# A change to a kernel

A Trainium2 kernel in raw Bass. Each change is traced through the code before it is run; then its result is given, and at the end why.

## The inputs

From the reference program:

~~~python
D_MODEL = 1024
BATCH = 1
SEQ = 256
DEPTH = 2
GRID_W = 64
CTX_LEN = 256
ATT_HEADS = 8
ATT_KV_HEADS = 2
ATT_HEAD_DIM = 64
ATT_GROUP = ATT_HEADS // ATT_KV_HEADS
WINDOW = 128
ATT_BLOCK = 128
ATT_SPAN = ATT_BLOCK + 2 * WINDOW
ROPE_THETA = 10000.0
ML_HEADS = 4
ML_QK_DIM = 64
ML_V_DIM = 128
ML_CHUNK = 64
ML_CONV = 5
GATE_CAP = 15.0
ATT_WIDTH = ATT_HEADS * ATT_HEAD_DIM
ATT_KV_WIDTH = ATT_KV_HEADS * ATT_HEAD_DIM
ML_QK_WIDTH = ML_HEADS * ML_QK_DIM
ML_WIDTH = ML_HEADS * ML_V_DIM
ML_GATES = 4 * ML_HEADS
MIX_WIDTH = ATT_WIDTH + ML_WIDTH
SPLIT_SIZES = (ATT_WIDTH, ATT_KV_WIDTH, ATT_KV_WIDTH, ML_QK_WIDTH, ML_QK_WIDTH, ML_WIDTH, ML_WIDTH, ML_GATES)
IN_WIDTH = ATT_WIDTH + 2 * ATT_KV_WIDTH + 2 * ML_QK_WIDTH + 2 * ML_WIDTH + ML_GATES
FFN_DIM = 2816
N_EXPERTS = 8
TOP_K = 2
EPS = 1e-6
HEAD_DIM = 64
N_MIX_HEADS = D_MODEL // HEAD_DIM
CONV_WIDTH = D_MODEL // 4
CONV_GROUPS = CONV_WIDTH // HEAD_DIM
RET_HEADS = (N_MIX_HEADS - CONV_GROUPS) // 2
def setup_inputs(seed=0):
    out = dict(first_inputs(seed))
    for name, value in second_inputs(seed + 1).items():
        if name != "x":
            out[name + "_2"] = value
    return out
def setup_inputs(seed=0):
    import zlib
    import numpy as np
    out = dict(_drawn_inputs(seed))
    spreads = {}
    factors = {'norm1_g': 3.488,
     'norm2_g': 3.143,
     'conv_b': 7.092,
     'attn_sink': 8.0,
     'g_att': 5.706,
     'g_ml': 7.583,
     'b_router': 8.0,
     'rel_bias_2': 5.198}
    for name, (base, spread) in spreads.items():
        noise = np.random.default_rng([zlib.crc32(name.encode()), seed]).standard_normal(out[name].shape)
        drawn = base * np.exp(spread * noise) if base else spread * noise
        out[name] = jnp.asarray(drawn.astype(out[name].dtype))
    for name, factor in factors.items():
        out[name] = (out[name] * factor).astype(out[name].dtype)
    return out
~~~

## The kernel

This version passes the check below. Parts that the changes do not touch are left out, as marked.

~~~python
import math
import numpy as np
import concourse.bass as bass
from concourse import mybir
from contextlib import ExitStack
F32 = mybir.dt.float32
F32R = mybir.dt.float32r
BF16 = mybir.dt.bfloat16
ALU = mybir.AluOpType
ACT = mybir.ActivationFunctionType
AX = mybir.AxisListType
RING = 4
# ... lines 13 to 31 left out
    at, out = 0, {}
# ... lines 33 to 42 left out
    at, out = 0, {}
# ... lines 44 to 88 left out
    eh = np.zeros((4, 4, 128))
    den = np.zeros((128, 4, 4))
    for h in range(4):
        eh[h, h] = 1
# ... lines 93 to 129 left out
    def up(self, *keys, free=()):
        self.n += 1
        for k in keys:
            self.value[k] = self.n
        for t in free:
            self.value["free", t] = self.n
        return self.sem, 1
# ... lines 137 to 139 left out
    def at(self, *key):
        if self.known:
            return self.sem, self.value[key]
        return self.sem, 0
    def now(self):
        return self.sem, self.n
class Lane:
    def __init__(self, e):
        self.e, self.seen = e, {}
    def wait_ge(self, sem, value):
        if self.seen.get(id(sem), 0) < value:
            self.seen[id(sem)] = value
            self.e.wait_ge(sem, value)
# ... lines 153 to 166 left out
def schedule():
# ... lines 168 to 177 left out
        groups = [range(k0, min(k0 + 8, nk)) for k0 in range(0, nk, 8)]
# ... lines 179 to 316 left out
    for l in range(2):
# ... lines 318 to 387 left out
            out.append(("evict2", ("d2", l, m)))
        out.append(("ahead", l, 1))
# ... lines 390 to 396 stand in the diff
    for st in steps:
        if st[0] == "sized":
# ... lines 399 to 401 left out
class Stream:
    def __init__(self, steps):
        self.at, self.plan, self.held, self.n = {}, [], [], 0
        self.unit, self.units, self.stage_of, self.first, self.last = {}, [], [], {}, []
        used = SLOT
        stage, stretch = None, 0
        for st in single(steps):
# ... lines 409 to 438 left out
def build(nc, np_cols, nc_cols):
    ctx = ExitStack()
    steps = schedule()
    W = Stream(steps)
    with ctx:
# ... lines 444 to 447 left out
        sums = Signal(sem("sums_done"))
        vec = Signal(sem("vector_done"))
        act = Signal(sem("scalar_done"))
        pool = Signal(sem("pool_done"))
# ... lines 452 to 471 left out
        CB = sb("constb", 384, BF16)
# ... lines 473 to 481 left out
        small = sb("small", 256)
        slots = sb("slots", 64)
        TOK = sb("tokens", 96)
# ... lines 485 to 488 left out
        CROW, JUNK, arena = share(("CROW", 2048, F32), ("JUNK", 2048, BF16), ("arena", 24432, F32))
# ... lines 490 to 508 left out
        def con(name, i=0, w=None, rows=128):
            o, full = clay[name]
            w = full if w is None else w
            o += i
            if o >= n_cs:
                return CD[0:rows, o - n_cs:o - n_cs + w]
            return CS[0:rows, o:o + w]
        def view(t, off, *dims):
            n = 1
            for d in dims:
                n *= d
            a = t[:, off:off + n]
            if len(dims) == 1:
                return a
            names = "abcd"[:len(dims)]
            return a.rearrange(f"p ({' '.join(names)}) -> p {' '.join(names)}",
                               **{names[i]: dims[i] for i in range(len(dims))})
# ... lines 526 to 534 left out
        IB, WM0, WM1 = CB[:, 0:128], CB[:, 128:256], CB[:, 256:384]
# ... lines 536 to 538 left out
        def MSV(l, name):
            return view(MS, 32 * l + (0 if name == "n1g" else 16), 8, 2)
        Q = view(arena, 0, 4, 512)
        KZ = view(arena, 2048, 4, 512)
        V_A = view(arena, 4096, 4, 128)
        OM = view(arena, 4608, 4, 512)
        QM = view(arena, 6656, 2, 512)
        KMZ = view(arena, 7680, 4, 512)
# ... lines 547 to 552 stand in the diff
        cv = view(arena, 14384, 4, 512)
        TMP1 = view(arena, 14384, 2, 512)
        MX = view(arena, 14864, 2, 512)
        KF = view(arena, 15408, 512)
        ON = view(arena, 15888, 512)
        WT = view(arena, 15888, 2, 512)
        GR = view(arena, 16656, 512)
        SQ1 = view(arena, 16384, 4, 512)
        SQN = view(arena, 0, 4, 512)
        SQA = view(arena, 18288, 4, 512)
        PB1 = view(arena, 18288, 4, 512)
        PT1 = view(arena, 20336, 4, 4, 128)
        AT = view(arena, 22384, 4, 512)
        SWR1 = view(arena, 0, 4, 512)
# ... lines 567 to 572 stand in the diff
        AS = view(AS0, 0, 2, 512)
        GSH, GSL = view(GSH0, 0, 2, 512), view(GSL0, 0, 2, 512)
# ... lines 575 to 597 left out
        RQ = view(arena2, 0, 3, 256)
# ... lines 599 to 612 left out
        TK = view(arena2, 14600, 3, 256)
# ... lines 614 to 622 left out
        def wap(piece, c=0, w=None):
            n, off, full = W.at[piece]
# ... lines 625 to 629 left out
        def unit(piece):
            u = W.unit[piece]
            stage = W.stage_of[u]
            i = (u - W.first[stage]) % UNITS
            w = W.at[piece][2]
            hi_, lo_ = UNIT_MEM[stage]
            return u, hi_[:, UNIT * i:UNIT * i + w], lo_[:, UNIT * i:UNIT * i + w]
# ... lines 637 to 660 stand in the diff
            b = order.pop(0)
            prior[tile] = holder.get(b)
# ... lines 663 to 665 left out
                if ("free", prior[tile]) in signal.value:
                    w.wait_ge(*signal.at("free", prior[tile]))
            return banks[bank[tile]]
        def take(w, tile):
            assign(tile)
            return cleared(w, tile)
        def give(*tiles):
            for t in tiles:
                order.append(bank[t])
        def psum(tile):
            return banks[bank.get(tile, 0)]
        def two_ways(e, w, signals, done, wide, body):
            seen, counts, begun = dict(w.seen), [s.n for s in signals], list(done)
            held = list(order), dict(bank), dict(holder)
# ... lines 680 to 691 left out
        def tensor_program(e):
            w = Lane(e)
            def mm(out, lhsT, rhs, start, stop):
                return e.matmul(out, lhsT, rhs, start=start, stop=stop, skip_group_check=True)
# ... lines 696 to 711 left out
            def moments(tile, nblk, nt, src):
                b = take(w, tile)
                for k in range(0, nblk, 2):
                    w.wait_ge(*pool.at("pair", tile, k))
                    for t in range(nt):
                        i = mm(b[:, t:t + 1], src(k)[:, 128 * t:128 * t + 128], con("one", 0, 1), k == 0 and t == 0,
                               k == nblk - 2)
                    i.then_inc(*sums.up(("moment", tile, k)))
                sums.note(tile)
                give(tile)
            def everywhere(tile, col, cols, offset=0, held=False, taken=False):
                b = psum(("wide", tile)) if taken else take(w, ("wide", tile))
                for n_, c in enumerate(cols):
                    o = offset + 128 * n_
                    i = mm(b[:, o:o + 128], TOK[:, col + c:col + c + 1].to_broadcast([128, 128]), con("I"), True, True)
                i.then_inc(*sums.up(("wide", tile)))
                if not held:
                    give(("wide", tile))
            def spread_root(tile, nt, fill=0):
                b = take(w, ("wide", tile))
                idle(b, fill)
                w.wait_ge(*act.at("root", tile))
# ... lines 734 to 753 left out
            def by_halves(st, tile, dst, hi, lo, ready):
                pieces = st[2]
                done = 0
                for n_, p in enumerate(pieces):
                    u, wh, wl = unit(p[0])
                    w.wait_ge(*lo_ready.at(u))
                    for j in range(len(p[3])):
# ... lines 761 to 763 left out
                        first, last_ = k == 0, n_ == len(pieces) - 1 and j == len(p[3]) - 1
# ... lines 765 to 769 left out
            def attend(l, i):
                tiles = tiles1(l)
                n_t = len(tiles)
                if i < n_t:
# ... lines 774 to 785 left out
                    if c:
                        lo = 384 if qb == 0 else 256
# ... lines 788 to 807 left out
                    tile = ("av", l, c, h // 2)
# ... lines 809 to 818 left out
                    op.then_inc(*sums.up(("values", l, j), *([tile] if qb else [])))
                    if qb:
                        give(tile)
            def beside(l, name):
                if name[0] == "g":
# ... lines 824 to 828 left out
                    mm(b[0:4, :], con("sel", 4 * gi, 4, 16), GR[0:16, :], True, True).then_inc(*sums.up(tile))
                    give(tile)
                elif name == "emt_mm":
                    b = take(w, ("emt", l))
                    w.wait_ge(*act.at("em", l))
# ... lines 834 to 837 left out
                    op.then_inc(*sums.up(("emt", l)))
                    give(("emt", l))
                elif name == "uc_mm":
                    b = take(w, ("uc", l))
                    w.wait_ge(*vec.at("u", l))
                    for d in range(2):
                        for s in range(4):
                            c0 = 16 * d + 4 * s
# ... lines 846 to 851 stand in the diff
                for k in ks:
                    p = (tile, k)
# ... lines 854 to 862 left out
            def conv_in(l):
                t0 = 256 * l
                tiles = [("cp", l, j) for j in range(4)]
# ... lines 866 to 894 left out
            def memory(l):
                t0 = 256 * l
                tbs = range(2 * l, 4)
                stat = ("stat", l, "att")
                def turned(h):
                    b = take(w, ("turned", l, h))
                    w.wait_ge(*vec.at("scaled1", l, h))
                    for t in tbs:
# ... lines 903 to 950 stand in the diff
                    join_part(l, m, range(4))
                    for h in ((0, 1), (2,), (), (3,))[m]:
                        turned(h)
            def route():
# ... lines 955 to 957 left out
                rows = take(w, ("logit rows",))
# ... lines 959 to 961 left out
                m.then_inc(*sums.up(("logit rows",)))
# ... lines 963 to 978 left out
                tri, ones = con("tri"), con("one")
# ... lines 980 to 987 left out
            def pick(e_):
# ... lines 989 to 991 left out
                for d in range(8):
                    dst = bs[d // 2][:, 256 * (d % 2):256 * (d % 2) + 256]
# ... lines 994 to 1008 left out
            def up_unit(st, wide):
# ... lines 1010 to 1023 left out
                for sbk in ((1, 0) if wide else (0,)):
                    dst = psum(("ab", e_, j, 2 * w_i + sbk))[:, 0:cw_]
# ... lines 1026 to 1191 left out
                    tile = ("stat", 0, "n1g")
# ... lines 1193 to 1299 left out
                    tile = ("vm", l, part, tb)
# ... lines 1301 to 1394 left out
                    tile = ("stat", "second")
# ... lines 1396 to 1445 left out
        def scalar_program(e):
# ... lines 1447 to 1449 left out
            def copy(out, in_):
                return e.copy(out, in_)
            def apply(out, in_, func, bias=0.0, scale=1.0):
                return e.activation(out, in_, func, bias=bias, scale=scale)
# ... lines 1454 to 1462 left out
            def squares(tile, src, SQ, n, nblk, ready, before=None, bufs=4):
                for k in range(nblk):
                    w.wait_ge(*ready(k))
                    if k >= bufs:
                        w.wait_ge(*sums.at("moment", tile, k // 2 * 2 - bufs))
                    elif before is not None:
                        w.wait_ge(*before)
                    apply(SQ[:, k % bufs, 0:n], src(k), ACT.Square).then_inc(*act.up(("square", tile, k)))
# ... lines 1471 to 1476 left out
            def root(tile, nt):
                w.wait_ge(*vec.at("recip", tile))
                apply(TOK[:, 0:nt], TOK[:, 0:nt], ACT.Sqrt).then_inc(*act.up(("root", tile)))
# ... lines 1480 to 1492 left out
            def attend(l, i):
                tiles = tiles1(l)
# ... lines 1495 to 1515 left out
            def beside(l, name):
                t0 = 256 * l
                lf = LF[0:4, :, :]
                if name == "convs":
                    for j in range(4):
                        s0 = 0 if (j >= 2 or t0 == 0) else 1
                        lo = 256 * s0
                        bias = par(f"cb{l}", j)
                        w.wait_ge(*vec.at("conv", l, j))
                        if j < 2:
                            apply(QM[:, j, lo:512], cv[:, j, lo:512], ACT.Silu, bias=bias).then_inc(*act.up(("convs", l)))
                        else:
                            w.wait_ge(*pool.at("clear", l, 1))
                            for r in (0, 64):
                                h = 2 * (j - 2) + r // 64
                                apply(KMZ[r:r + 64, h, :], cv[r:r + 64, j, :], ACT.Silu,
                                      bias=bias[r:r + 64, :]).then_inc(*act.up(("convs", l)))
# ... lines 1533 to 1535 left out
                elif name == "lf_exp":
                    w.wait_ge(*act.at("g", l, 3))
                    apply(lf, lf, ACT.Exp, scale=-1.0).then_inc(*act.up(("lf_exp", l)))
                elif name == "lf_ln":
                    w.wait_ge(*act.at("lf_exp", l))
                    apply(lf, lf, ACT.Ln, bias=1.0).then_inc(*act.up(("lf_ln", l)))
# ... lines 1542 to 1547 stand in the diff
                def first_of(h):
                    g = 2 * h
                    w.wait_ge(*vec.at("den", l, g))
                    for t in range(2 * l, 4):
                        tile = ("num", l, g, t // 2)
                        apply(NT[:, t, 128 * h:128 * h + 128], psum(tile)[:, 129 * (t % 2):129 * (t % 2) + 128], ACT.Identity,
                              scale=DEN[:, g, t:t + 1]).then_inc(*act.up(("first", l, h), free=[tile]))
                def square_of(h):
                    w.wait_ge(*vec.at("both", l, h))
                    if h >= 2:
                        w.wait_ge(*act.at("hs", l, h - 2))
                    for t in range(2 * l, 4):
                        e.activation(HS[:, h % 2, 128 * t:128 * t + 128], NT[:, t, 128 * h:128 * h + 128], ACT.Square, bias=0.0,
                                     scale=1.0, accum_out=HRT[:, h, t:t + 1]).then_inc(*act.up(("hs", l, h)))
                def root_of(h0, h1):
# ... lines 1563 to 1594 stand in the diff
            def halves(wide, fn):
                if wide:
# ... lines 1597 to 1711 left out
                        tile = ("stat", 1, "n1g")
# ... lines 1713 to 1770 left out
                    tile = ("stat", 0, "n2g")
# ... lines 1772 to 1809 left out
                    tile = ("stat", 1, "n2g")
# ... lines 1811 to 1833 left out
                    tile = ("stat", "second")
# ... lines 1835 to 1899 left out
        def vector_program(e):
# ... lines 1901 to 1904 left out
            def tt(out, a, b, op):
                return e.tensor_tensor(out, a, b, op)
            def ts(out, a, s1, s2, op0, op1=None):
                if s2 is None:
                    return e.tensor_scalar(out, a, s1, None, op0)
                return e.tensor_scalar(out, a, s1, s2, op0, op1)
            def stt(out, a, s, b, op0, op1):
                return e.scalar_tensor_tensor(out=out, in0=a, scalar=s, in1=b, op0=op0, op1=op1)
# ... lines 1913 to 1976 left out
            def attend(l, i):
                tiles = tiles1(l)
# ... lines 1979 to 1992 left out
                        tile = ("av", l, c, h // 2)
# ... lines 1994 to 1996 left out
            def beside(l, name):
                t0 = 256 * l
                if name[:4] == "conv" and name != "convs":
                    j = int(name[4])
                    s0 = 0 if (j >= 2 or t0 == 0) else 1
                    src = CP[:, j, :].rearrange("p (s c) -> p s c", s=2)
                    dst = cv[:, j, :].rearrange("p (s c) -> p s c", s=2)[:, s0:2, :]
# ... lines 2004 to 2033 left out
                elif name == "mx0":
                    w.wait_ge(*vec.at("u", l))
                    w.wait_ge(*pool.at("mxz", l))
                    scan(MX[0:4, 0, :], LF[0:4, 0, :], LF[0:4, 0, :], 0.0, ALU.max, ALU.max).then_inc(*vec.up(("mx0", l)))
                elif name == "mx1":
                    scan(MX[0:4, 1, 0:256][:, ::-1], LF[0:4, 1, 0:256][:, ::-1], LF[0:4, 1, 0:256][:, ::-1], 0.0, ALU.max,
                         ALU.max).then_inc(*vec.up(("mx1", l)))
                elif name == "mx2":
                    w.wait_ge(*vec.at("mx1", l))
                    scan(MX[0:4, 1, 256:512][:, ::-1], LF[0:4, 1, 256:512][:, ::-1], LF[0:4, 1, 256:512][:, ::-1],
                         MX[0:4, 1, 0:1], ALU.max, ALU.max).then_inc(*vec.up(("mx2", l)))
                elif name == "bcmx":
                    w.wait_ge(*vec.at("mx2", l))
                    tt(BC[0:4, :, :], BC[0:4, :, :], MX[0:4, :, :], ALU.add).then_inc(*vec.up(("bcmx", l)))
                elif name == "nm":
                    w.wait_ge(*vec.at("bcmx", l))
                    ts(MX[0:4, :, :], MX[0:4, :, :], -1.0, None, ALU.mult).then_inc(*vec.up(("nm", l)))
                elif name == "emt":
# ... lines 2052 to 2057 stand in the diff
                stat = ("stat", l, "att")
                def denominator(g):
                    h, d = g // 2, g % 2
                    w.wait_ge(*sums.at("num", l, g))
                    w.wait_ge(*vec.at("emt", l))
                    parts = [(slice(2 * tp, 2 * tp + 2),
                              psum(("num", l, g, tp))[:, 0:258].rearrange("p (t c) -> p t c", c=129)[:, :, 128]) for tp in range(l, 2)]
                    for ts_, total in parts:
                        stt(DEN[:, g, ts_], total, -1.0, EMT[:, ts_, 4 * d + h], ALU.mult,
                            ALU.max).then_inc(*vec.up(("floor", l, g)))
                    w.wait_ge(*vec.now())
                    for ts_, total in parts:
                        tt(DEN[:, g, ts_], total, DEN[:, g, ts_], ALU.max).then_inc(*vec.up(("size", l, g)))
                    w.wait_ge(*vec.now())
                    e.reciprocal(DEN[:, g, 2 * l:4], DEN[:, g, 2 * l:4]).then_inc(*vec.up(("den", l, g)))
                def second_of(h):
                    g = 2 * h + 1
                    w.wait_ge(*act.at("first", l, h))
                    w.wait_ge(*vec.at("den", l, g))
                    for t in range(2 * l, 4):
                        tile = ("num", l, g, t // 2)
                        nt = NT[:, t, 128 * h:128 * h + 128]
                        stt(nt, psum(tile)[:, 129 * (t % 2):129 * (t % 2) + 128], DEN[:, g, t:t + 1], nt, ALU.mult,
                            ALU.add).then_inc(*vec.up(("both", l, h), free=[tile]))
                def inverse_of(h):
                    r = HRT[:, h, 2 * l:4]
                    w.wait_ge(*act.at("hs", l, h))
                    ts(r, r, 1.0 / 128.0, EPS, ALU.mult, ALU.add).then_inc(*vec.up(("hsm", l, h)))
                    w.wait_ge(*vec.now())
                    e.reciprocal(r, r).then_inc(*vec.up(("hrecip", l, h)))
                def scaled(h):
                    nt = NT[:, 2 * l:4, 128 * h:128 * h + 128]
                    w.wait_ge(*act.at("hroot", l, h))
                    tt(nt, nt, HRT[:, h, 2 * l:4].unsqueeze(2).to_broadcast([128, 4 - 2 * l, 128]),
                       ALU.mult).then_inc(*vec.up(("scaled1", l, h)))
                def gated(h):
                    tile = ("turned", l, h)
                    w.wait_ge(*sums.at(*tile))
# ... lines 2096 to 2139 stand in the diff
                inverse_of(3)
                for h in range(3):
# ... lines 2142 to 2144 left out
            def residual(tile, l, m, chunk, lo, key):
                w.wait_ge(*sums.at(*tile))
                for c, (u_, v_) in ((0, (256, 512)), (1, (0, 256))):
                    if u_ >= lo:
                        stt(X[:, m, u_:v_], psum(tile)[:, u_ - lo:v_ - lo], MD(l)[:, 8 * chunk + m, c:c + 1], X[:, m, u_:v_],
                            ALU.mult, ALU.add).then_inc(*vec.up(key, free=[tile]))
# ... lines 2151 to 2368 left out
                    tile = ("stat", 0, "n1g")
# ... lines 2370 to 2391 left out
                        e.tensor_copy(CB[:, :], bstage).then_inc(*vec.up(("masks",)))
# ... lines 2393 to 2614 left out
        def gpsimd_program(e):
            w = Lane(e)
            def clear(ap, *key):
                e.memset(ap, 0.0).then_inc(*pool.up(key))
            def pairs(tile, SQ, n, nblk, bufs=4):
                for k in range(0, nblk, 2):
                    w.wait_ge(*act.at("square", tile, k + 1))
                    sq = SQ[:, k % bufs, 0:n]
                    e.tensor_tensor(sq, sq, SQ[:, (k + 1) % bufs, 0:n], ALU.add).then_inc(*pool.up(("pair", tile, k)))
            def blocks(l, n, prev, last):
                for k in range(1, last + 1):
                    w.wait_ge(*vec.at(prev, l, k))
                    if k > 1:
                        w.wait_ge(*pool.at("blocks", l, n, k - 1))
                    e.tensor_tensor(XS, XS if k > 1 else X[:, 0, xs], X[:, k, xs], ALU.add).then_inc(
                        *pool.up(("blocks", l, n, k)))
            def running_sum(tile, n, SQ=SQ1):
                for k in range(1, 6):
# ... lines 2633 to 2635 left out
                    e.tensor_tensor(SQ[:, 0, 0:n], SQ[:, 0, 0:n], SQ[:, 1 + (k - 1) % 3, 0:n], ALU.add).then_inc(
                        *pool.up(("added", tile, k)))
            for st in single(steps):
                kind, l = st[0], st[1] if len(st) > 1 else None
# ... lines 2640 to 2645 stand in the diff
                elif kind == "route":
                    running_sum(("stat", 1, "n2g"), 256)
                elif kind == "wo2_end":
                    blocks(l, 0, "wo2", 5)
                elif kind == "evict2" and l[0] == "d2" and l[2] == 7:
                    blocks(l[1], 1, "d2", 6)
                elif kind == "mix":
                    if l == 1:
                        running_sum(("stat", 1, "n1g"), 512, SQN)
                        w.wait_ge(*sums.at("stat", 1, "n1g"))
                    clear(arena[:, 11792:13872], "clear", l, 2)
                    clear(arena[:, 7680:9728], "clear", l, 1)
                    clear(arena[:, 2048:4096], "clear", l, 0)
                    e.memset(V_M[:, :, :, 128:129], 1.0).then_inc(*pool.up(("ones", l)))
                elif kind == "rest" and st[2] == "mxz":
# ... lines 2661 to 2666 stand in the diff
                    e.dma_start(scratch[h], view(BIAS, 384 * (h % 2), 384)).then_inc(s_bias[h % 2], 16)
                elif kind == "ffn_gate" and l == 11:
# ... lines 2669 to 2763 left out
    I = {k: np.ascontiguousarray(v) for k, v in inputs.items()}
# ... lines 2765 to 2779 left out
~~~

## The check

Each version is built for the chip and then run in the instruction-level simulator with its race detector on. The run must end, and the outputs must be finite and agree with the reference within bounds. A version can fail by a data race, a semaphore race, a deadlock, NaN or inf, wrong values, a read of memory that it has not written, or a refusal by the build. The simulator fills memory that was never written with NaN and refuses most reads of bytes that still belong to an earlier tile.

## Change 1, to the kernel above

~~~diff
--- before.py
+++ after.py
@@ -390,7 +390,9 @@
         out.append(("norm", l, 1))
     return out
 REST = ["g0", "g1", "g2", "g3", "lf_exp", "lf_ln", "lf_neg", "on",
-        "bc0", "bc1", "bc2", "u", "mx0", "mx1", "mx2", "bcmx", "em", "nm", "emt_mm", "uc_mm", "emt", "uc"]
+        "bc0", "bc1", "bc2", "u", "mx0", "mx1", "mx2", "bcmx", "em", "nm", "emt_mm", "uc_mm", "emt", "uc", "ends", "since",
+        "ends_mm", "kw", "since_exp", "kw_exp"]
+ORDER = ((0, 1, 2, 3), (1, 0, 3, 2))
 CAT_ORDER = (3, 4, 5, 6, 7, 0, 1, 2)
 CHUNKS = [(512 * j, min(512, FF - 512 * j)) for j in range(6)]
 def single(steps):
@@ -547,6 +549,11 @@
         V_M = view(arena, 9728, 4, 4, 129)
         CP = view(arena, 11792, 4, 520)
         ROW = view(arena, 11792, 2, 512)
+        SINCE = view(arena, 11792, 2, 512)
+        ENDS = view(arena, 15888, 2, 4, 4)
+        KS = view(arena, 2048, 2, 3, 256)
+        QE = (view(arena, 3584, 2, 512), view(arena, 12816, 2, 512))
+        STATE = view(arena, 20336, 2, 2, 3, 129)
         DEN, HRT, EMT = view(TOK, 8, 8, 4), view(TOK, 40, 4, 4), view(TOK, 56, 4, 8)
         LF = view(arena, 12816, 2, 512)
         BC = view(arena, 13840, 2, 512)
@@ -567,6 +574,9 @@
         HS = view(arena, 17264, 2, 512)
         NT = view(HT, 0, 4, 512)
         UC = small[:, 128:160]
+        KW = view(small, 96, 2, 4, 4)
+        BASE = view(small, 224, 2, 4, 2)
+        DECAY = view(TOK, 88, 2, 2, 2)
         bg = small[0:16, 24:25]
         GK = view(small, 160, 4, 16)
         G = view(G0, 0, NF, 512)
@@ -637,24 +647,11 @@
         def tiles1(l):
             return [(2 * hp + r, c, qb) for c in range(l, 2) for hp in range(4) for qb in range(2) for r in range(2)]
         tiles2 = [(2 * hp + r, qb) for hp in range(3) for qb in range(2) for r in range(2)]
-        items = [(h, d, s) for h in range(4) for d in range(2) for s in ((0, 1, 2, 3), (1, 0, 3, 2))[d]]
-        def ranges(l, d, s):
-            t0 = 256 * l
-            if d == 0:
-                full = [(128 * (s + 1), 512)]
-            elif s < 2:
-                full = [(0, 128 * s), (256, 512)]
-            else:
-                full = [(256, 128 * s)]
-            full = [(max(a, t0), e) for a, e in full if e > max(a, t0)]
-            dg = 128 * s if 128 * s >= t0 else None
-            merged = []
-            for a, e in sorted(full + ([(dg, dg + 128)] if dg is not None else [])):
-                if merged and merged[-1][1] == a:
-                    merged[-1] = (merged[-1][0], e)
-                else:
-                    merged.append((a, e))
-            return full, dg, merged
+        groups = [(h, d) for h in range(4) for d in range(2)]
+        def end_column(l, d, s):
+            if l and s == ORDER[d][0]:
+                s = ORDER[d][1]
+            return 128 * s + (127 if d == 0 else 0)
         bank, holder, prior = {}, {}, {}
         order = []
         def assign(tile):
@@ -846,6 +843,12 @@
                             op = mm(b[:, c0:c0 + 4], LF[0:4, d, 128 * s:128 * s + 128], con("I", 0, 4, 4), True, True)
                     op.then_inc(*sums.up(("uc", l)))
                     give(("uc", l))
+                elif name == "ends_mm":
+                    b = take(w, ("ends", l))
+                    w.wait_ge(*vec.at("ends", l))
+                    mm(b[:, 0:32], con("one", 0, 128, 4), view(arena, 15888, 32)[0:4, :], True,
+                       True).then_inc(*sums.up(("ends", l)))
+                    give(("ends", l))
             def join_part(l, m, ks):
                 t0 = 256 * l
                 tile = ("wo", l, m)
@@ -903,48 +906,94 @@
                         op = e.transpose(b[:, 128 * t:128 * t + 128], NT[:, t, 128 * h:128 * h + 128], con("I"))
                     op.then_inc(*sums.up(("turned", l, h)))
                     give(("turned", l, h))
-                for i in range(len(items) + 2):
-                    if i < len(items):
-                        h, d, s = items[i]
-                        if i % 4 == 0:
-                            nb = take(w, ("nb", l, i // 4))
-                            w.wait_ge(*vec.at("nm", l))
-                            mm(nb[:, t0:512], con("eh", 128 * h, 128), MX[:, d, t0:512], True,
-                               True).then_inc(*sums.up(("nb", l, i // 4)))
-                        b = take(w, ("ms", l, i))
-                        cover = ranges(l, d, s)[2]
-                        lo, hi = cover[0][0], cover[-1][1]
-                        mm(b[:, lo:hi], KMZ[:, h, 128 * s:128 * s + 128], QM[:, h // 2, lo:hi], True,
-                           True).then_inc(*sums.up(("ms", l, i)))
-                    if 1 <= i < len(items) + 1:
-                        give(("ms", l, i - 1))
-                        if i % 4 == 0:
-                            give(("nb", l, i // 4 - 1))
+                def keys_by_token(s):
+                    b = take(w, ("kt", l, s))
+                    w.wait_ge(*act.at("convs", l))
+                    for h in range(4):
+                        op = e.transpose(b[:, 128 * h:128 * h + 128], KMZ[:, h, 128 * s:128 * s + 128], con("I"))
+                    op.then_inc(*sums.up(("kt", l, s)))
+                    give(("kt", l, s))
+                def own_block(h):
+                    b = take(w, ("ms", l, h))
+                    for t in tbs:
+                        c = slice(128 * t, 128 * t + 128)
+                        op = mm(b[:, c], KMZ[:, h, c], QM[:, h // 2, c], True, True)
+                    op.then_inc(*sums.up(("ms", l, h)))
+                def exponents(g):
+                    h, d = groups[g]
+                    b = take(w, ("nb", l, g))
+                    w.wait_ge(*vec.at("nm", l))
+                    w.wait_ge(*vec.at("masks"))
+                    mm(b[:, t0:512], con("eh", 128 * h, 128), MX[:, d, t0:512], True, False)
+                    for t in tbs:
+                        op = mm(b[:, 128 * t:128 * t + 128], IB, (WM1, WM0)[d], False, True)
+                    op.then_inc(*sums.up(("nb", l, g)))
+                    give(("nb", l, g))
+                def states(p, d):
+                    w.wait_ge(*pool.at("ones", l))
+                    w.wait_ge(*act.at("vm", l, 1, 2))
+                    w.wait_ge(*vec.at("vm", l, 1, 3))
+                    for j in range(3):
+                        s = ORDER[d][j]
+                        tile = ("st", l, p, d, max(j, l))
+                        if j == 0 or j > l:
+                            take(w, tile)
+                        w.wait_ge(*vec.at("ks", l, d, j))
+                        op = mm(psum(tile)[:, 0:258], KS[:, d, j, 128 * p:128 * p + 128], V_M[:, s, 2 * p:2 * p + 2, :],
+                                j == 0 or j > l, j >= l)
+                        if j >= l:
+                            op.then_inc(*sums.up(tile))
+                            give(tile)
+                def decayed(p, d):
+                    b = take(w, ("since", l, p, d))
+                    w.wait_ge(*act.at("since", l))
+                    mm(b[:, t0:512], con("eh", 256 * p + 64, 128), SINCE[:, d, t0:512], True, True).then_inc(*sums.up(("since", l, p, d)))
+                    give(("since", l, p, d))
+                def numerators(g):
+                    h, d = groups[g]
+                    tiles = [("num", l, g, tp) for tp in range(l, 2)]
+                    for tile in tiles:
+                        take(w, tile)
+                    seen = set()
+                    for j, t in enumerate(ORDER[d]):
+                        if t not in tbs:
+                            continue
+                        dst = psum(("num", l, g, t // 2))[:, 129 * (t % 2):129 * (t % 2) + 129]
+                        if j:
+                            w.wait_ge(*pool.at("state", l))
+                            w.wait_ge(*vec.at("qe", l, h // 2, d))
+                            w.wait_ge(*act.at("first state", l, h // 2, d))
+                            if j - 1 > l:
+                                w.wait_ge(*vec.at("state", l, h // 2, d, j - 1))
+                            mm(dst, QE[h // 2][:, d, 128 * t:128 * t + 128], STATE[:, h % 2, d, j - 1, :], t // 2 not in seen, False)
+                            seen.add(t // 2)
+                        w.wait_ge(*vec.at("sw", l, g))
+                        op = mm(dst, SWR1[:, g % 4, 128 * t:128 * t + 128], V_M[:, t, h, :], t // 2 not in seen, True)
+                        seen.add(t // 2)
+                    op.then_inc(*sums.up(("num", l, g)))
+                    give(*tiles)
+                for s in range(4):
+                    keys_by_token(s)
+                for i in range(len(groups) + 2):
+                    if i < len(groups):
+                        h, d = groups[i]
+                        if d == 0:
+                            own_block(h)
+                        exponents(i)
+                        if d == 1:
+                            give(("ms", l, h))
+                        if h % 2 == 0:
+                            decayed(h // 2, d)
+                            states(h // 2, d)
+                    if i == 2:
+                        moments(stat, 4, len(tbs), lambda k: SQA[:, k, :])
+                    if i == 4:
+                        w.wait_ge(*act.at("root", stat))
+                        everywhere(stat, 0, range(len(tbs)), held=True)
+                    if i == 6:
+                        give(("wide", stat))
                     if i >= 2:
-                        j = i - 2
-                        h, d, s = items[j]
-                        g = j // 4
-                        tiles = [("num", l, g, tp) for tp in range(l, 2)]
-                        if j % 4 == 0:
-                            for tile in tiles:
-                                take(w, tile)
-                            w.wait_ge(*pool.at("ones", l))
-                        w.wait_ge(*vec.at("sw", l, j))
-                        blocks = [t for a, z in ranges(l, d, s)[2] for t in range(a // 128, z // 128)]
-                        for n_, t in enumerate(blocks):
-                            first = j % 4 == 0 and all(t_ // 2 != t // 2 for t_ in blocks[:n_])
-                            op = mm(psum(("num", l, g, t // 2))[:, 129 * (t % 2):129 * (t % 2) + 129],
-                                    SWR1[:, j % 4, 128 * t:128 * t + 128], V_M[:, s, h, :], first, False)
-                        op.then_inc(*sums.up(("mv", l, j), *([("num", l, g)] if j % 4 == 3 else [])))
-                        if j % 4 == 3:
-                            give(*tiles)
-                        if i == 3:
-                            moments(stat, 4, len(tbs), lambda k: SQA[:, k, :])
-                        if i == 6:
-                            w.wait_ge(*act.at("root", stat))
-                            everywhere(stat, 0, range(len(tbs)), held=True)
-                        if i == 9:
-                            give(("wide", stat))
+                        numerators(i - 2)
                 sums.note(("memory", l))
                 for m in range(4):
                     take(w, ("wo", l, m))
@@ -1542,6 +1591,13 @@
                 elif name == "em":
                     w.wait_ge(*vec.at("bcmx", l))
                     apply(BC[0:4, :, :], BC[0:4, :, :], ACT.Exp, scale=-1.0).then_inc(*act.up(("em", l)))
+                elif name == "since_exp":
+                    w.wait_ge(*vec.at("since", l))
+                    apply(SINCE[0:4, :, :], SINCE[0:4, :, :], ACT.Exp).then_inc(*act.up(("since", l)))
+                elif name == "kw_exp":
+                    w.wait_ge(*vec.at("kw", l))
+                    apply(KW, KW, ACT.Exp).then_inc(*act.up(("kw", l)))
+                    apply(DECAY, DECAY, ACT.Exp).then_inc(*act.up(("decay", l)))
             def memory(l):
                 t0 = 256 * l
                 stat = ("stat", l, "att")
@@ -1563,32 +1619,41 @@
                     w.wait_ge(*vec.at("hrecip", l, h1 - 1))
                     apply(HRT[:, h0:h1, 2 * l:4], HRT[:, h0:h1, 2 * l:4],
                           ACT.Sqrt).then_inc(*act.up(*[("hroot", l, h) for h in range(h0, h1)]))
-                for j in range(len(items)):
-                    h, d, s = items[j]
-                    full, dg, cover = ranges(l, d, s)
-                    ucol = UC[:, 16 * d + 4 * s + h:16 * d + 4 * s + h + 1]
-                    nb = psum(("nb", l, j // 4))
-                    w.wait_ge(*sums.at("nb", l, j // 4))
+                def weights(g):
+                    h, d = groups[g]
+                    tile = ("nb", l, g)
+                    w.wait_ge(*sums.at(*tile))
                     w.wait_ge(*vec.at("uc", l))
-                    if j >= 2:
-                        w.wait_ge(*vec.at("sw", l, j - 2))
-                    if dg is not None:
-                        w.wait_ge(*vec.at("diag", l, j))
-                    for a, z in full:
-                        apply(WT[:, j % 2, a:z], nb[:, a:z], ACT.Exp,
-                              bias=ucol).then_inc(*act.up(("far", l, j), ("wt", l, j), free=[("nb", l, j // 4)]))
-                    if dg is not None:
-                        apply(WT[:, j % 2, dg:dg + 128], WT[:, j % 2, dg:dg + 128],
-                              ACT.Exp).then_inc(*act.up(("wt", l, j)))
-                    if j == 1:
-                        squares(stat, lambda k: AT[:, k, t0:512], SQA, 512 - t0, 4, lambda k: vec.at("av", l, 1, 3),
-                                sums.at("stat", l, "n1g"))
-                    if j == 4:
+                    if g >= 2:
+                        w.wait_ge(*vec.at("sw", l, g - 2))
+                    for t in range(2 * l, 4):
+                        c = slice(128 * t, 128 * t + 128)
+                        apply(WT[:, g % 2, c], psum(tile)[:, c], ACT.Exp,
+                              bias=UC[:, 16 * d + 4 * t + h:16 * d + 4 * t + h + 1]).then_inc(*act.up(("wt", l, g), free=[tile]))
+                def first_state(p, d):
+                    tile = ("st", l, p, d, l)
+                    w.wait_ge(*sums.at(*tile))
+                    w.wait_ge(*pool.at("state", l))
+                    if p:
+                        for r in range(2):
+                            w.wait_ge(*sums.at("num", l, groups.index((r, d))))
+                    for r in range(2):
+                        copy(STATE[64 * r:64 * r + 64, r, d, l, :], psum(tile)[64 * r:64 * r + 64, 129 * r:129 * r + 129]).then_inc(
+                            *act.up(("first state", l, p, d), free=[tile]))
+                squares(stat, lambda k: AT[:, k, t0:512], SQA, 512 - t0, 4, lambda k: vec.at("av", l, 1, 3),
+                        sums.at("stat", l, "n1g"))
+                for i in range(len(groups) + 2):
+                    if i < len(groups):
+                        h, d = groups[i]
+                        weights(i)
+                        if h % 2 == 0:
+                            first_state(h // 2, d)
+                    if i == 3:
                         root(stat, 4 - 2 * l)
-                    if j % 8 == 5:
-                        first_of(j // 8)
-                    if j % 8 == 2 and j > 8:
-                        square_of(j // 8 - 1)
+                    if i >= 2 and i % 2 == 0:
+                        first_of((i - 2) // 2)
+                    if i >= 4 and i % 2 == 0:
+                        square_of((i - 4) // 2)
                 root_of(0, 3)
                 square_of(3)
                 root_of(3, 4)
@@ -2052,6 +2117,38 @@
                     evict(("emt", l), EMT[:, 2 * l:4, :], psum(("emt", l))[:, 16 * l:32].rearrange("p (t c) -> p t c", c=8))
                 elif name == "uc":
                     evict(("uc", l), UC, psum(("uc", l))[:, 0:32])
+                elif name == "ends":
+                    w.wait_ge(*vec.at("nm", l))
+                    for d in range(2):
+                        for s in range(4):
+                            c = end_column(l, d, s)
+                            ts(ENDS[0:4, d, s, :], con("I", 0, 4, 4), MX[0:4, d, c:c + 1], None, ALU.mult).then_inc(
+                                *vec.up(("ends", l)))
+                elif name == "since":
+                    w.wait_ge(*vec.at("nm", l))
+                    w.wait_ge(*pool.at("since", l))
+                    for d in range(2):
+                        for j in range(1, 4):
+                            t = ORDER[d][j]
+                            c = end_column(l, d, ORDER[d][j - 1])
+                            if t >= 2 * l:
+                                ts(SINCE[0:4, d, 128 * t:128 * t + 128], MX[0:4, d, 128 * t:128 * t + 128], MX[0:4, d, c:c + 1],
+                                   None, ALU.subtract).then_inc(*vec.up(("since", l)))
+                elif name == "kw":
+                    tile = ("ends", l)
+                    w.wait_ge(*sums.at(*tile))
+                    w.wait_ge(*vec.at("uc", l))
+                    ends = psum(tile)[:, 0:32]
+                    tt(view(small, 96, 32), UC, ends, ALU.add).then_inc(*vec.up(("kw sum", l)))
+                    for r in range(2):
+                        rows = slice(64 * r, 64 * r + 64)
+                        ts(BASE[rows, :, :, :], ends.rearrange("p (d s a b) -> p d s a b", d=2, s=4, a=2)[rows, :, :, :, r], -1.0,
+                           None, ALU.mult).then_inc(*vec.up(("base", l), free=[tile]))
+                    w.wait_ge(*vec.now())
+                    for d in range(2):
+                        for j in range(1, 3):
+                            tt(DECAY[:, d, j - 1, :], BASE[:, d, ORDER[d][j - 1], :], BASE[:, d, ORDER[d][j], :],
+                               ALU.subtract).then_inc(*vec.up(("kw", l)))
             def memory(l):
                 t0 = 256 * l
                 nT = 512 - t0
@@ -2096,44 +2193,68 @@
                     w.wait_ge(*act.at("sig", l, h))
                     stt(H[:, 4 + h, t0:512], psum(tile)[:, t0:512], par(f"gml{l}", h), OM[:, h, t0:512], ALU.mult,
                         ALU.mult).then_inc(*vec.up(("cat", l, h), free=[tile]))
-                for i in range(len(items) + 2):
-                    if i < len(items):
-                        h, d, s = items[i]
-                        dg = ranges(l, d, s)[1]
-                        ucol = UC[:, 16 * d + 4 * s + h:16 * d + 4 * s + h + 1]
-                        if dg is not None:
-                            w.wait_ge(*sums.at("nb", l, i // 4))
-                            w.wait_ge(*vec.at("uc", l))
-                            for k in range(i // 4 * 4, i):
-                                if ranges(l, *items[k][1:])[0]:
-                                    w.wait_ge(*act.at("far", l, k))
-                            if i >= 2:
-                                w.wait_ge(*vec.at("sw", l, i - 2))
-                            stt(WT[:, i % 2, dg:dg + 128], psum(("nb", l, i // 4))[:, dg:dg + 128], ucol,
-                                con("mf" if d == 0 else "mb"), ALU.add,
-                                ALU.add).then_inc(*vec.up(("diag", l, i), free=[("nb", l, i // 4)]))
-                    if 1 <= i < len(items) + 1:
-                        j = i - 1
-                        w.wait_ge(*sums.at("ms", l, j))
-                        w.wait_ge(*act.at("wt", l, j))
-                        if j >= 4:
-                            w.wait_ge(*sums.at("mv", l, j - 4))
-                        for a, z in ranges(l, *items[j][1:])[2]:
-                            stt(SWR1[:, j % 4, a:z], psum(("ms", l, j))[:, a:z], 0.125, WT[:, j % 2, a:z], ALU.mult,
-                                ALU.mult).then_inc(*vec.up(("sw", l, j), free=[("ms", l, j)]))
-                    j = i - 2
-                    if j == 2:
+                def keys(s):
+                    tile = ("kt", l, s)
+                    w.wait_ge(*sums.at(*tile))
+                    w.wait_ge(*act.at("kw", l))
+                    w.wait_ge(*sums.at("sc", l, len(tiles1(l)) - 1))
+                    src = psum(tile)[:, :].rearrange("p (a b c) -> p a b c", a=2, c=64)[:, :, 0:4:3, :]
+                    for d in range(2):
+                        if ORDER[d].index(s) < 3:
+                            j = ORDER[d].index(s)
+                            tt(KS[:, d, j, :].rearrange("p (a b c) -> p a b c", a=2, c=64), src,
+                               KW[:, d, s, :].rearrange("p (a b) -> p a b", a=2).unsqueeze(3).to_broadcast([128, 2, 2, 64]),
+                               ALU.mult).then_inc(*vec.up(("ks", l, d, j), free=[tile]))
+                def decayed(p, d):
+                    tile = ("since", l, p, d)
+                    w.wait_ge(*sums.at(*tile))
+                    w.wait_ge(*sums.at("values", l, len(tiles1(l)) - 1))
+                    stt(QE[p][:, d, t0:512], QM[:, p, t0:512], 0.125, psum(tile)[:, t0:512], ALU.mult, ALU.mult).then_inc(
+                        *vec.up(("qe", l, p, d), free=[tile]))
+                def next_states(p, d):
+                    w.wait_ge(*act.at("first state", l, p, d))
+                    w.wait_ge(*act.at("decay", l))
+                    for j in range(l + 1, 3):
+                        tile = ("st", l, p, d, j)
+                        w.wait_ge(*sums.at(*tile))
+                        if j > l + 1:
+                            w.wait_ge(*vec.now())
+                        for r in range(2):
+                            rows = slice(64 * r, 64 * r + 64)
+                            stt(STATE[rows, r, d, j, :], STATE[rows, r, d, j - 1, :], DECAY[rows, d, j - 1, p:p + 1],
+                                psum(tile)[rows, 129 * r:129 * r + 129], ALU.mult, ALU.add).then_inc(
+                                *vec.up(("state", l, p, d, j), free=[tile]))
+                def weighted(g):
+                    h = groups[g][0]
+                    tile = ("ms", l, h)
+                    w.wait_ge(*sums.at(*tile))
+                    w.wait_ge(*act.at("wt", l, g))
+                    if g >= 4:
+                        w.wait_ge(*sums.at("num", l, g - 4))
+                    stt(SWR1[:, g % 4, t0:512], psum(tile)[:, t0:512], 0.125, WT[:, g % 2, t0:512], ALU.mult,
+                        ALU.mult).then_inc(*vec.up(("sw", l, g), free=[tile]))
+                for s in range(4):
+                    keys(s)
+                for i in range(len(groups) + 2):
+                    if i < len(groups):
+                        h, d = groups[i]
+                        if h % 2 == 0:
+                            decayed(h // 2, d)
+                        weighted(i)
+                        if h % 2 == 0:
+                            next_states(h // 2, d)
+                    if i == 3:
                         inverse(stat, 4 - 2 * l, 1.0 / 512.0, EPS)
-                    for k in {5: (0, 1), 6: (2, 3)}.get(j, ()):
+                    for k in {5: (0, 1), 6: (2, 3)}.get(i, ()):
                         w.wait_ge(*sums.at("wide", stat))
                         stt(AT[:, k, t0:512], AT[:, k, t0:512], par(f"gatt{l}", k), psum(("wide", stat))[:, 0:nT], ALU.mult,
                             ALU.mult).then_inc(*vec.up(("att_norm", l, k), free=[("wide", stat)]))
-                    if j >= 0 and j % 4 == 3:
-                        denominator(j // 4)
-                    if j > 0 and j % 8 == 0:
-                        second_of(j // 8 - 1)
-                    if j > 8 and j % 8 == 3:
-                        inverse_of(j // 8 - 1)
+                    if i >= 2:
+                        denominator(i - 2)
+                    if i >= 3 and i % 2 and i < 9:
+                        second_of((i - 3) // 2)
+                    if i >= 5 and i % 2:
+                        inverse_of((i - 5) // 2)
                 second_of(3)
                 for h in range(3):
                     scaled(h)
@@ -2640,6 +2761,8 @@
                 if kind == "silu":
                     e.memset(ones1, 1.0).then_inc(*pool.up(("ones1",)))
                 elif kind == "memory":
+                    w.wait_ge(*sums.at("values", l, len(tiles1(l)) - 1))
+                    clear(arena[:, 20336:20336 + 1548], "state", l)
                     pairs(("stat", l, "att"), SQA, 512 - 256 * l, 4)
                 elif kind == "ffn":
                     running_sum(("stat", 0, "n2g"), 512)
@@ -2661,6 +2784,8 @@
                     w.wait_ge(*act.at("kz", l, 2))
                     w.wait_ge(*vec.at("kz", l, 3))
                     clear(arena[:, 14864:15888], "mxz", l)
+                    w.wait_ge(*vec.at("u", l))
+                    clear(arena[:, 11792:12816], "since", l)
                 elif kind == "ffn_gate" and 5 <= l < 11:
                     h = l - 5
                     w.wait_ge(*vec.at("relc", h))
~~~

### Trace

**1. Hunks in order.**
- `REST` gains six names; `ORDER` is added.
- New views: SINCE 11792–12816, ENDS 15888–15920, KS 2048–3584, QE[0] 3584–4608, QE[1] 12816–13840, STATE 20336–21884, KW small 96–128, BASE small 224–240, DECAY TOK 88–96.
- `items`/`ranges` become `groups` and `end_column`.
- TensorE: `ends_mm`, and a chunked `memory` with tiles kt, ms, nb, since, st, num.
- ScalarE: `since_exp`, `kw_exp`, `weights`, `first_state`; `squares` moves to the front.
- VectorE: `ends`, `since`, `kw`, `keys`, `decayed`, `next_states`, `weighted`.
- Pool: clears of STATE and SINCE.

**2. Sizes.** STATE is 2·2·3·129 = 1548, the cleared width. KW ends where UC (128) starts; BASE starts at 224, where GK (160+64) ends. DECAY starts at 88, where EMT (56+32) ends, and fills TOK to 96. Other users of small 96–128 are left out.

**3. Is the algebra right?** After `nm`, MX holds −m. KW = exp(u − m_end), DECAY = exp(m_prev − m_cur), SINCE = exp(m_c − m_t): all exponents are ≤ 0, since m is a running max. At l=1, `end_column` maps the first block to the second's end, so j=0 and j=1 share a reference and accumulate in tile index `max(j, l)` = 1 (start at j=0, stop at j=1). `next_states` then runs j=2 only, from index 1, which `first_state` wrote as `STATE[..., d, l, :]`. For l=0 it runs j=1,2 from index 0. `numerators` reads `j - 1` at both. Consistent.

**4. Head layout.** KMZ head h is nonzero in rows 0–63 for even h and 64–127 for odd h. After the transposes, a pair occupies 64-wide pieces 0 and 3 of four: `[:, :, 0:4:3, :]`. `con("eh", 256 * p + 64, 128)` gives head 2p to 64 columns and 2p+1 to the next 64, matching QM. BASE takes head 2a+r for rows 64r, matching DECAY's use. STATE's other half stays zero from the clear, so each head sees only its own rows.

**5. Full-partition reads.** `decayed` on TensorE reads all 128 rows of SINCE while only rows 0:4 are written. `clear(arena[:, 11792:12816], "since", l)` fills them, and vector `since` waits for it. Columns not written in rows 0:4 become exp(0) = 1 and stay finite. Does the clear hit live CP? Vector's `conv` precedes `u`, for which Pool waits. ROW's uses are left out.

**6. Overlays.**
- KS over KZ: `keys` waits for the last `sc`.
- QE[0] over KZ/V_A: waits for the last `values`.
- STATE over PT1: Pool waits for the last `values`.
- SWR1 over Q: follows `keys`, hence `sc`, on VectorE.
- - QE[1] over LF: LF's last readers are the scans and `uc_mm`, whose result VectorE has evicted.
- ENDS lies in `cv` and WT. `emt`'s eviction follows `em` on ScalarE, placed after `convs`; WT is written after `sums nb`, later than `ends_mm` on TensorE.

**7. Does the earlier `squares` race with PB1 in SQA's bytes?** It used to follow `sums nb`. Now it waits for `vec.at("av", l, 1, 3)`, the last av tile, whose eviction needs the last values; TensorE matmuls complete in order, so its earlier PB1 reads have finished. The remaining `attend` code is left out. No race follows from the printed lines.

**8. STATE and SWR1 reuse.** For p=1, d=0, `first_state` waits for num of groups 0 and 2, the readers of STATE[:, 0..1, 0]. `next_states` waits for `first state`, so its writes are covered too. `weighted(4)` waits for num 0 before overwriting SWR1 slot 0. WT slot g%2 waits for `sw` g−2.

**9. Can that wait deadlock?** Run l=0 with banks queued 0..7. kt0–3 take 0–3, ms0 4, nb0 5, since 6, st 7,0,1. At i=1: nb1 2, since 3, st 5,6,7. At i=2: ms1 0, nb2 1, stat 2, num0 4 and 3. At i=3: nb3 5, num1 6 and 7. At i=4: ms2 1, nb4 2, since 4, st 3,5,0, wide 6, num2 7 and 2.
ScalarE's `first_state(1,0)` needs num2. Bank 7's prior num1 is freed by `second_of(0)` at vector i=3; bank 2's prior nb4 by `weights(4)`, ahead of `first_state` on ScalarE. No cycle.

**10. Later trips.** i=5: nb5 4, since 3 (freed by `first_state(1,0)`), st 5,0,7, num3 2 and 4. Bank 7 needs `first_of(1)`, at ScalarE i=4, with den 2 from vector i=4; bank 4 needs `weights(5)`, before `first_state(1,1)`. i=6: ms3 1, nb6 3, num4 5 and 0. i=7: nb7 7, num5 2 and 4. i=8: num6 3 and 6, wide's last reader being vector i=6. i=9: num7 5 and 0. `square_of(2)` at i=8 needs `second_of(2)` at vector i=7; `inverse_of(2)` at i=9 needs hs 2. It closes without a cycle. In REST, VectorE's `kw` waits for `ends_mm`, which needs `ends`, placed earlier.

**11. PSUM flags.** The Trainium skill's PSUM page says `first_mm` clears a bank's bits but not its data. In `numerators`, `t // 2 not in seen` starts each bank once; the second block's first matmul finds clear bits and overwrites, then the next adds. `own_block` starts per block on disjoint columns with no accumulation. `exponents` starts once, then adds masks. Sound.

**12. Mask choice.** `(WM1, WM0)[d]` replaces mf/mb. It needs WM1 to allow key row ≤ query column, diagonal included. The definitions are left out; with scores laid out [key, query], the next-block window mask has exactly this form. No contradiction is visible.

**13. Operand legality.** `next_states` takes STATE, DECAY and output from the same start partition with one PSUM tensor. `kw` has one PSUM input. GpSimd touches SBUF only. The `states` rhs is contiguous [128, 2, 129] against 258 columns: one bank, equal count. The keys `("vm", l, 1, 2)` and `("vm", l, 1, 3)` are recorded in left-out lines.

**14. Weighing.** No printed line leads to a failure. The riskiest new access is STATE's reuse by the second head pair, closed by `w.wait_ge(*sums.at("num", l, groups.index((r, d))))`. Residual risk sits in the mask orientation and left-out users of the reused columns. The forecast is a pass.

Verdict before the run: it passes the check (chance of passing: 75 in 100).

### Result

The version passed the check. It also gave the right result on a Trainium2 chip.

## Why change 1 passed

A near version failed with a data race:

~~~text
RaceCondition: Serialization hazard (Pool instruction with Q7 core 0 writing SBUF partitions 64-79 then Pool instruction with Q7 core 4 writing SBUF partitions 64-79): the earlier instruction is Pool instruction #12 and engine Pool is only synchronized with Pool instructions through #11 when the current instruction issues; two Q7 cores both reading, or both writing, the same 16 SBUF partitions at the same time can corrupt data and hang the Pool engine (seen on trn2 hardware). Make the Pool engine wait for the earlier instruction's completion before it issues the current one.
Earlier instruction:
[cut]
~~~

From that version to this one:

~~~diff
--- before.py
+++ after.py
@@ -2763,6 +2763,5 @@
                 elif kind == "memory":
                     w.wait_ge(*sums.at("values", l, len(tiles1(l)) - 1))
-                    for r in range(2):
-                        clear(arena[64 - 64 * r:128 - 64 * r, 20336 + 774 * r:20336 + 774 * r + 774], "state", l)
+                    clear(arena[:, 20336:20336 + 1548], "state", l)
                     pairs(("stat", l, "att"), SQA, 512 - 256 * l, 4)
                 elif kind == "ffn":
~~~

The fragile spot is Pool's added zeroing of STATE, followed by `pairs(("stat", l, "att"), ...)`. `clear(arena[:, 20336:20336 + 1548], "state", l)` starts at partition 0, as do the `SQ[:, ...]` operands of `pairs`. Since the Q7 cores are counted from an operand's start partition, each core meets the same 16 partitions in both instructions.

The near version cleared only the rows that each r leaves unwritten. Its r = 0 clear covered partitions 64 to 127, so core 0 wrote 64-79; a 128-partition instruction from 0 puts core 4 there. The message names this hazard: "Q7 core 0 writing SBUF partitions 64-79 then ... Q7 core 4". The r = 1 clear covered only 0 to 63, so the later instruction is likely the first `tensor_tensor` of `pairs`; the message's instruction list is cut.

Nothing printed orders that pair: `pairs` waits for `act.at("square", tile, k + 1)`, and the printed waits before `squares` do not include Pool's `"state"`. The bytes are disjoint (SQA ends at 20336, where STATE begins), so the conflict lies in the cores' partitions. The rule comes from the message; the Trainium skill's GPSIMD page agrees that consecutive Pool instructions are no barrier between cores.

The trace in hindsight. The bank numbers, overlays and sizes that steps 2, 6, 9 and 10 list recount correctly, though step 6 leaves out that ENDS (15888–15920) also lies in KF (15408–15920) and ON (15888–16400), whose uses are not printed. No step, however, asked which Q7 core serves which partitions: step 13 stops at "GpSimd touches SBUF only", and step 14 named STATE's reuse as the riskiest access, while the near run broke at its clear. The pass was reached without closing that risk. Steps 9 and 10, which trace the banks and waits for a cycle, carried the forecast. Step 12 guessed the mask orientation from left-out definitions; steps 5, 7 and 13 leaned on left-out code for ROW, `attend` and the `vm` keys. The passing check and the right chip result answer those doubts for this version as run.

To carry over. When a change adds a Pool memset next to other Pool work, compare the start partitions of the operands that the two instructions write: where the partition ranges overlap, differing starts put different Q7 cores writing the same 16 partitions even for disjoint bytes, so a wait on the earlier instruction's completion or an explicit drain is needed.
